# A change to a kernel

A Trainium2 kernel in Tile. Each change is traced through the code before it is run; then its result is given, and at the end why.

## The inputs

From the reference program:

~~~python
D_MODEL = 1024
BATCH = 1
SEQ = 2048
DEPTH = 1
DEC_BATCH = 8
DEC_SEQ = 4
PAST_LEN = 16384
PAGE_SIZE = 128
D_POOL = D_MODEL // 4
POOL_WINDOWS = (2, 4, 8, 16)
N_POOL_GROUPS = len(POOL_WINDOWS)
POOL_GW = D_POOL // N_POOL_GROUPS
POOL_CTX = max(POOL_WINDOWS) - 1
D_RNN = D_MODEL // 2
RG_BLOCKS = 8
RG_BW = D_RNN // RG_BLOCKS
RNN_CONV = 4
RG_C = 8.0
XA_HEADS = 4
XA_HEAD_DIM = 64
D_XA = XA_HEADS * XA_HEAD_DIM
D_MIX = D_POOL + D_RNN + D_XA
D_IN = D_POOL + 2 * D_RNN + D_XA
N_MEM = 256
D_FF = 3 * D_MODEL
FFN_CONV = 3
EPS = 1e-6
kernel_name = "hybrid_pool_rglru_xattn_convffn_step"
~~~

The reference program's inputs, by name, type and shape:

~~~text
x_prompt: float32 [1, 2048, 1024]
x_sample: float32 [8, 4, 1024]
mem_prompt: float32 [1, 256, 1024]
state_pool: float32 [1, 8, 15, 256]
state_rnn_conv: float32 [1, 8, 3, 512]
state_rnn_h: float32 [1, 8, 512]
state_ffn_conv: float32 [1, 8, 2, 3072]
cache_mem_k: float32 [1, 8, 256, 4, 64]
cache_mem_v: float32 [1, 8, 256, 4, 64]
g_mix_norm: float32 [1, 1024]
w_in: float32 [1, 1024, 1536]
w_pool: float32 [1, 4, 64, 64]
pool_scale: float32 [1, 256]
rnn_conv_w: float32 [1, 4, 512]
rnn_conv_b: float32 [1, 512]
w_rg_a: float32 [1, 8, 64, 64]
b_rg_a: float32 [1, 512]
w_rg_x: float32 [1, 8, 64, 64]
b_rg_x: float32 [1, 512]
rg_lambda: float32 [1, 512]
g_mem_norm: float32 [1, 1024]
w_mem_k: float32 [1, 1024, 256]
w_mem_v: float32 [1, 1024, 256]
g_mix_out: float32 [1, 1024]
w_out: float32 [1, 1024, 1024]
g_ffn_norm: float32 [1, 1024]
w_ff_gate: float32 [1, 1024, 3072]
w_ff_up: float32 [1, 1024, 3072]
ffn_conv_w: float32 [1, 3, 3072]
ffn_conv_b: float32 [1, 3072]
w_ff_down: float32 [1, 3072, 1024]
g_final: float32 [1024]
~~~

## The kernel

This version passes the check below.

~~~python
from contextlib import ExitStack
import concourse.bass as bass
import concourse.tile as tile
from concourse import mybir
from concourse.masks import make_identity
from concourse._compat import with_exitstack
F32 = mybir.dt.float32
F32R = mybir.dt.float32r
I32 = mybir.dt.int32
AF = mybir.ActivationFunctionType
ALU = mybir.AluOpType
AX = mybir.AxisListType
P = 128
KD = 8
EPS = 1e-6
SEQ = 2048
NB = 8
NT = 4
ND = NB * NT
NMEM = 256
NF = 24
NCOL = [344, 344, 348, 348, 348, 348]
TOK = [(86, 4)] * 2 + [(116, 3)] * 4
COFF = [0, 344, 688, 1036, 1384, 1732]
NS = 6
NBLK = 3
WMAX = 348
PC = {}
_o = 0
for _n, _w in (("g_mix", 8), ("g_ffn", 8), ("g_fin", 8), ("g_mem", 8), ("g_out", 8), ("pscale", 2),
               ("rcw", 16), ("rcb", 4), ("ba", 4), ("bx", 4), ("lam", 4), ("fcw", 72), ("fcb", 24)):
    PC[_n] = _o
    _o += _w
NPC = _o
@with_exitstack
def hybrid_kernel(ctx: ExitStack, tc: tile.TileContext, I, O):
    nc = tc.nc
    V = nc.vector
    S = nc.scalar
    G = nc.gpsimd
    T = nc.tensor
    cp = ctx.enter_context(tc.tile_pool(name="cp", bufs=1))
    wp = ctx.enter_context(tc.tile_pool(name="wp", bufs=1, reuse_waits="tile"))
    dr = ctx.enter_context(tc.tile_pool(name="dr", bufs=1, space=bass.MemoryType.DRAM))
    ctx.enter_context(tc.manual_schedule(engines={mybir.EngineType.SP}))
    class Weave:
        def __init__(self):
            self.t = 0.0
            self.bg = []
        def add(self, gen, delay=0.0):
            self.bg.append([self.t + delay, gen])
        def tick(self, dt):
            self.t += dt
            for it in list(self.bg):
                if it[0] <= self.t:
                    self.step(it)
                    break
        def step(self, it):
            try:
                cost, wait = next(it[1])
                self.t += cost
                it[0] = self.t + wait
            except StopIteration:
                self.bg.remove(it)
        def drain(self):
            while self.bg:
                it = min(self.bg, key=lambda z: z[0])
                self.t = max(self.t, it[0])
                self.step(it)
    pv = cp.tile([P, NPC], F32, name="pv")
    S.dma_start(out=pv, in_=I["pv"])
    ident = cp.tile([P, P], F32, name="ident")
    make_identity(nc, ident)
    ones = cp.tile([P, 3], F32, name="ones")
    V.memset(ones[:, 0:1], 1.0 / 1024)
    V.memset(ones[:, 1:2], 1.0 / 512)
    V.memset(ones[:, 2:3], 1.0 / 256)
    bd_src = I["bd"].rearrange("p (c j) -> p c j", c=10)
    halo = cp.tile([P, NF, 2], F32, name="halo")
    def pcol(name, j):
        return pv[:, PC[name] + j:PC[name] + j + 1]
    lam = pv[:, PC["lam"]:PC["lam"] + 4]
    sp = cp.tile([P, 6, 4], F32, name="sp")
    nl, ab, yy, zz, z2, pp = (sp[:, i, :] for i in range(6))
    V.tensor_scalar(out=nl, in0=lam, scalar1=-1.0, scalar2=None, op0=ALU.mult)
    V.tensor_tensor(out=ab, in0=lam, in1=nl, op=ALU.max)
    S.activation(out=yy, in_=ab, func=AF.Exp, scale=-1.0)
    V.tensor_scalar(out=zz, in0=yy, scalar1=2.0, scalar2=None, op0=ALU.add)
    V.reciprocal(out=zz, in_=zz)
    V.tensor_tensor(out=zz, in0=zz, in1=yy, op=ALU.mult)
    V.tensor_tensor(out=z2, in0=zz, in1=zz, op=ALU.mult)
    V.tensor_scalar(out=pp, in0=z2, scalar1=1.0 / 17, scalar2=None, op0=ALU.mult)
    for c in (15, 13, 11, 9, 7, 5, 3):
        V.scalar_tensor_tensor(out=pp, in0=pp, scalar=1.0 / c, in1=z2, op0=ALU.add, op1=ALU.mult)
    V.scalar_tensor_tensor(out=pp, in0=pp, scalar=1.0, in1=zz, op0=ALU.add, op1=ALU.mult)
    V.tensor_scalar(out=nl, in0=nl, scalar1=0.0, scalar2=8.0, op0=ALU.max, op1=ALU.mult)
    sc8 = cp.tile([P, 4], F32, name="sc8")
    V.scalar_tensor_tensor(out=sc8, in0=pp, scalar=16.0, in1=nl, op0=ALU.mult, op1=ALU.add)
    def split(hi, lo, src):
        S.activation(out=hi, in_=src, func=AF.Copy)
        V.tensor_tensor(out=lo, in0=src, in1=hi.bitcast(F32), op=ALU.subtract)
    def load_w(src, name):
        st = wp.tile([P, 1024], F32, tag="stg", bufs=3, name="st_" + name)
        nc.sync.dma_start(out=st, in_=src)
        hi = wp.tile([P, 1024], F32R, tag="w", bufs=16, name="h_" + name)
        lo = wp.tile([P, 1024], F32R, tag="w", bufs=16, name="l_" + name)
        split(hi, lo, st)
        return hi, lo
    def rsqrt(rs, v, th):
        V.tensor_scalar(out=rs.bitcast(I32), in0=v.bitcast(I32), scalar1=-0.5, scalar2=1597463007.0,
                        op0=ALU.mult, op1=ALU.add)
        for _ in range(3):
            V.scalar_tensor_tensor(out=th, in0=rs, scalar=-0.5, in1=rs, op0=ALU.mult, op1=ALU.mult)
            V.tensor_tensor(out=th, in0=th, in1=v, op=ALU.mult)
            V.scalar_tensor_tensor(out=rs, in0=th, scalar=1.5, in1=rs, op0=ALU.add, op1=ALU.mult)
    def rms_stat(sq_list, one, tj, J, st, rs, name):
        m = len(sq_list) * J
        for h, L in enumerate(sq_list):
            for j in range(J):
                for i, q in enumerate(L):
                    T.matmul(st[:tj, 400 + h * J + j:401 + h * J + j], q[:, j * tj:(j + 1) * tj],
                             ones[:, one:one + 1], start=(i == 0), stop=(i == len(L) - 1))
        vv = cp.tile([P, 8], F32, tag="vv", bufs=2, name="vv" + name)
        th = cp.tile([P, 8], F32, tag="th", bufs=2, name="th" + name)
        V.tensor_scalar(out=vv[:tj, :m], in0=st[:tj, 400:400 + m], scalar1=EPS, scalar2=None, op0=ALU.add)
        rsqrt(rs[:tj, :m], vv[:tj, :m], th[:tj, :m])
    def rms_bcast(rs, H, n, tj, J, st, out):
        for h in range(H):
            for j in range(J):
                T.transpose(st[:, h, j * tj:(j + 1) * tj],
                            rs[:tj, h * J + j:h * J + j + 1].to_broadcast([tj, P]), ident[:tj, :tj])
        S.activation(out=out, in_=st[:, 0:H, 0:n], func=AF.Copy)
    def rms(sq_list, one, n, tj, J, st, out, name):
        rs = cp.tile([P, 8], F32, tag="rs", bufs=2, name="rs" + name)
        rms_stat(sq_list, one, tj, J, st[:, 0, :], rs, name)
        rms_bcast(rs, len(sq_list), n, tj, J, st, out)
    def mix_tile(b, grp):
        return dr.tile([P, 4, 2, NCOL[2 * b]], F32, name=f"mix{grp}{b}")
    mix_r = [mix_tile(b, "r") for b in range(NBLK)]
    mix_p = [mix_tile(b, "p") for b in range(NBLK)]
    xs = I["x"]
    def x_src(s):
        return xs[:, COFF[s] * 8:(COFF[s] + NCOL[s]) * 8].rearrange("p (k t) -> p k t", k=8)
    ps_cm = tc.tile_pool(name="ps", bufs=1, space=bass.MemoryType.PSUM, reuse_waits="tile")
    ps = ps_cm.__enter__()
    xp_cm = tc.tile_pool(name="xp", bufs=1, reuse_waits="tile")
    xp = xp_cm.__enter__()
    rsx = cp.tile([P, NS, 4], F32, name="rsx")
    XT = {}
    def psA(name):
        return ps.tile([P, 2, 512], F32, tag="A", bufs=2, name=name)
    def psC(name):
        return ps.tile([P, 512], F32, tag="C", bufs=4, name=name)
    def prep(src, n, g, name, parts=2):
        x = xp.tile([P, 8, n], F32, tag="x", bufs=1, name="x" + name)
        hi = xp.tile([P, 8, n], F32R, tag="xh", bufs=2, name="xh" + name)
        lo = xp.tile([P, 8, n], F32R, tag="xl", bufs=2, name="xl" + name)
        w = KD // parts
        for h in range(parts):
            nc.sync.dma_start(out=x[:, w * h:w * h + w, :], in_=src[:, w * h:w * h + w, :])
            for k in range(w * h, w * h + w):
                S.activation(out=hi[:, k, :], in_=x[:, k, :], func=AF.Copy, scale=pcol(g, k))
                V.scalar_tensor_tensor(out=lo[:, k, :], in0=x[:, k, :], scalar=pcol(g, k), in1=hi[:, k, :].bitcast(F32),
                                       op0=ALU.mult, op1=ALU.subtract)
        return x, hi, lo
    def proj2(w0, w1, x, n, name, wv):
        pt = psA(name)
        for j, (wh, wl) in enumerate((w0, w1)):
            for k in range(KD):
                ks = slice(k * P, (k + 1) * P)
                T.matmul(pt[:, j, 0:n], wh[:, ks], x[1][:, k, :], start=(k == 0), stop=False)
                T.matmul(pt[:, j, 0:n], wh[:, ks], x[2][:, k, :], start=False, stop=False)
                T.matmul(pt[:, j, 0:n], wl[:, ks], x[1][:, k, :], start=False, stop=(k == KD - 1))
                wv.tick(0.45)
        return pt
    def bcn(rb, p0, n):
        return rb[:, None, p0:n].to_broadcast([P, 2, n - p0])
    def g_stat(sq_list, one, tj, J, rs, name):
        rms_stat([sq_list], one, tj, J, psC("st" + name), rs, name)
        yield 0.11 * J * len(sq_list), 4.0
    def g_bcast(rs, n, tj, J, rb, name):
        st = psC("bc" + name)
        for j in range(J):
            T.transpose(st[:, j * tj:(j + 1) * tj], rs[:tj, j:j + 1].to_broadcast([tj, P]), ident[:tj, :tj])
        S.activation(out=rb, in_=st[:, 0:n], func=AF.Copy)
        yield 0.1 * J, 1.0
    def g_mix(o, nch, sqn, one, s, dst, g0, name):
        n = NCOL[s]
        tj, J = TOK[s]
        S.activation(out=sqn, in_=o, func=AF.Square)
        w = nch
        while w > 1:
            w //= 2
            G.tensor_tensor(out=sqn[:, 0:w, :], in0=sqn[:, 0:w, :], in1=sqn[:, w:2 * w, :], op=ALU.add)
        yield 0.0, 2.0 + 1.2 * nch
        rs = cp.tile([P, 8], F32, tag="rs", bufs=2, name="rs" + name)
        yield from g_stat([sqn[:, 0, :]], one, tj, J, rs, name)
        rb = xp.tile([P, n], F32, tag="rb2", bufs=1, name="rb" + name)
        yield from g_bcast(rs, n, tj, J, rb, name)
        for c in range(nch):
            V.scalar_tensor_tensor(out=o[:, c, :], in0=o[:, c, :], scalar=pcol("g_out", g0 + c), in1=rb,
                                   op0=ALU.mult, op1=ALU.mult)
        G.dma_start(out=dst, in_=o)
    with tc.tile_pool(name="rp", bufs=1, reuse_waits="tile") as rp, \
            tc.manual_schedule(engines={mybir.EngineType.PE}):
        wv = Weave()
        def tmp(name, shape):
            return rp.tile(shape, F32, tag="tmp", bufs=6, name=name)
        def squares(x, n, name):
            l = []
            for h in range(2):
                sq = rp.tile([P, 4, n], F32, tag="sq", bufs=2, name=f"sq{h}{name}")
                S.activation(out=sq, in_=x[:, 4 * h:4 * h + 4, :], func=AF.Square)
                G.tensor_tensor(out=sq[:, 0:2, :], in0=sq[:, 0:2, :], in1=sq[:, 2:4, :], op=ALU.add)
                G.tensor_tensor(out=sq[:, 0, :], in0=sq[:, 0, :], in1=sq[:, 1, :], op=ALU.add)
                l.append(sq[:, 0, :])
            return l
        def new_rb(name):
            return xp.tile([P, WMAX], F32, tag="rb", bufs=2, name="rb" + name)
        RB = {}
        def g_norm(x, s, name):
            n = NCOL[s]
            tj, J = TOK[s]
            l = squares(x, n, name)
            yield 0.0, 10.0
            yield from g_stat(l, 0, tj, J, rsx[:, s, :], name)
            RB[s] = new_rb(name)
            yield from g_bcast(rsx[:, s, :], n, tj, J, RB[s][:, 0:n], name)
        wkv = []
        msrc = I["mem"].rearrange("p (k t) -> p k t", k=8)
        mx = prep(msrc, NMEM, "g_mem", "m", 4)
        for i in range(4):
            wkv.append(load_w(I["wkv"][:, i * 1024:(i + 1) * 1024], f"wkv{i}"))
        rsm = cp.tile([P, 2], F32, name="rsm")
        msq = squares(mx[0], NMEM, "m")
        xq = {0: prep(x_src(0), NCOL[0], "g_mix", "r0")}
        wr = [load_w(I["w_in"][2 + c], f"wr{c}") for c in range(2)]
        wv.add(g_norm(xq[0][0], 0, "r0"), 13.0)
        pt = psA("pkv")
        for k in range(KD):
            wh, wl = wkv[k // 2]
            ks = slice((k % 2) * 512, (k % 2) * 512 + 512)
            for mc in range(2):
                ms = slice(mc * P, (mc + 1) * P)
                T.matmul(pt[:, mc, :], mx[1][:, k, ms], wh[:, ks], start=(k == 0), stop=False)
                T.matmul(pt[:, mc, :], mx[1][:, k, ms], wl[:, ks], start=False, stop=False)
                T.matmul(pt[:, mc, :], mx[2][:, k, ms], wh[:, ks], start=False, stop=(k == KD - 1))
            wv.tick(1.3)
        kv = xp.tile([P, 2, 512], F32, name="kv")
        kT = xp.tile([P, 2, NMEM], F32, name="kT")
        def g_kv(pt):
            yield from g_stat(msq, 0, 128, 2, rsm, "m")
            for mc in range(2):
                S.activation(out=kv[:, mc, :], in_=pt[:, mc, :], func=AF.Copy, scale=rsm[:, mc:mc + 1])
            G.dma_start(out=O["kv"], in_=kv.rearrange("p c f -> p (c f)"))
            yield 0.0, 5.0
            for pr in range(2):
                pk = psC(f"pkT{pr}")
                for mc in range(2):
                    T.transpose(pk[:, mc * P:(mc + 1) * P], kv[:, mc, pr * P:(pr + 1) * P], ident)
                S.activation(out=kT[:, pr, :], in_=pk[:, 0:NMEM], func=AF.Copy)
            yield 0.5, 0.0
        wv.add(g_kv(pt))
        bdg = rp.tile([P, 8, P], F32, name="bdg")
        S.dma_start(out=bdg, in_=bd_src[:, 2:10, :])
        h_prev = rp.tile([P, 4], F32, name="hcar")
        V.memset(h_prev, 0.0)
        h0 = rp.tile([P, 4, NB], F32, name="h0")
        S.dma_start(out=h0, in_=I["h0"].rearrange("p (c b) -> p c b", c=4))
        xrd = rp.tile([P, 4, NB, 7], F32, name="xrd")
        S.dma_start(out=xrd, in_=I["conv"].rearrange("p (c b t) -> p c b t", c=4, b=NB))
        wr += [load_w(I["w_in"][2 + c], f"wr{c}") for c in range(2, 8)]
        xr_prev = {}
        def t0(z):
            return z[:, :, 0:ND].rearrange("p c (b t) -> p c b t", t=NT)[:, :, :, 0]
        def g_gates(s, c2, n, st):
            xc, r, ii = st["xc"], st["r"], st["i"]
            dec = s == 0
            for c in (2 * c2, 2 * c2 + 1):
                for d, (dst, bias) in enumerate(((r, "ba"), (ii, "bx"))):
                    pg = psC(f"pg{s}{c}{d}")
                    T.matmul(pg[:, 0:n], bdg[:, 4 * d + c, :], xc[:, c, :], start=True, stop=True)
                    S.activation(out=dst[:, c, :], in_=pg[:, 0:n], func=AF.Sigmoid, bias=pcol(bias, c))
                V.tensor_scalar(out=r[:, c, :], in0=r[:, c, :], scalar1=sc8[:, c:c + 1], scalar2=None, op0=ALU.mult)
                yield 1.2, 2.0
            if c2 == 1:
                th, a = st["th"], st["a"] = tmp(f"th{s}", [P, 4, n]), tmp(f"a{s}", [P, 4, n])
                S.activation(out=th, in_=r, func=AF.Tanh)
                S.activation(out=a, in_=r, func=AF.Exp, scale=-1.0)
                S.activation(out=r, in_=a, func=AF.Square)
                V.scalar_tensor_tensor(out=th, in0=r, scalar=1.0, in1=th, op0=ALU.add, op1=ALU.mult)
                S.activation(out=th, in_=th, func=AF.Sqrt)
                G.tensor_tensor(out=ii, in0=ii, in1=xc, op=ALU.mult)
                V.tensor_tensor(out=ii, in0=ii, in1=th, op=ALU.mult)
                if dec:
                    d0 = rp.tile([P, 4, NB], F32, name="d0")
                    V.tensor_tensor(out=d0, in0=t0(a), in1=h0, op=ALU.mult)
                    V.tensor_tensor(out=t0(ii), in0=t0(ii), in1=d0, op=ALU.add)
                    V.memset(t0(a), 0.0)
        for s in range(NS):
            n = NCOL[s]
            dec = s == 0
            p0 = ND if dec else 0
            npr = n - p0
            b, hb = divmod(s, 2)
            x = xq.pop(s)
            if s + 1 < NS:
                xq[s + 1] = prep(x_src(s + 1), NCOL[s + 1], "g_mix", f"r{s + 1}")
                if s:
                    wv.add(g_norm(xq[s + 1][0], s + 1, f"r{s + 1}"), 3.0)
            st = {k: tmp(f"{k}{s}", [P, 4, n]) for k in ("xc", "r", "i")}
            xc = st["xc"]
            for c2 in range(2):
                pt = proj2(wr[2 * c2], wr[2 * c2 + 1], x, n, f"pr{s}{c2}", wv)
                if s == 0 and c2 == 0:
                    while s not in RB:
                        wv.tick(0.5)
                    wv.add(g_norm(xq[1][0], 1, "r1"), 3.0)
                rb = RB[s]
                xr = rp.tile([P, 2, 3 + WMAX], F32, tag="xr", bufs=3, name=f"xr{s}{c2}")
                if dec:
                    V.memset(xr[:, :, 0:3], 0.0)
                else:
                    V.tensor_copy(xr[:, :, 0:3], xr_prev[c2])
                V.tensor_tensor(out=xr[:, :, 3:3 + npr], in0=pt[:, :, p0:n], in1=bcn(rb, p0, n), op=ALU.mult)
                if dec:
                    for j in range(2):
                        V.tensor_tensor(out=xrd[:, 2 * c2 + j, :, 3:7],
                                        in0=pt[:, j, 0:ND].rearrange("p (b t) -> p b t", t=NT),
                                        in1=rb[:, 0:ND].rearrange("p (b t) -> p b t", t=NT), op=ALU.mult)
                xr_prev[c2] = xr[:, :, npr:npr + 3]
                for j in range(2):
                    c = 2 * c2 + j
                    V.tensor_scalar(out=xc[:, c, p0:n], in0=xr[:, j, 3:3 + npr], scalar1=pcol("rcw", 4 * c + 3),
                                    scalar2=pcol("rcb", c), op0=ALU.mult, op1=ALU.add)
                    for i in range(3):
                        V.scalar_tensor_tensor(out=xc[:, c, p0:n], in0=xr[:, j, i:i + npr],
                                               scalar=pcol("rcw", 4 * c + i), in1=xc[:, c, p0:n],
                                               op0=ALU.mult, op1=ALU.add)
                    if dec:
                        xcd = xc[:, c, 0:ND].rearrange("p (b t) -> p b t", t=NT)
                        V.tensor_scalar(out=xcd, in0=xrd[:, c, :, 3:7], scalar1=pcol("rcw", 4 * c + 3),
                                        scalar2=pcol("rcb", c), op0=ALU.mult, op1=ALU.add)
                        for i in range(3):
                            V.scalar_tensor_tensor(out=xcd, in0=xrd[:, c, :, i:i + NT],
                                                   scalar=pcol("rcw", 4 * c + i), in1=xcd,
                                                   op0=ALU.mult, op1=ALU.add)
                wv.add(g_gates(s, c2, n, st), 4.0)
            g = tmp(f"g{s}", [P, 4, n])
            for c2 in range(2):
                pt = proj2(wr[4 + 2 * c2], wr[5 + 2 * c2], x, n, f"pq{s}{c2}", wv)
                V.tensor_tensor(out=g[:, 2 * c2:2 * c2 + 2, :], in0=pt[:, :, 0:n], in1=bcn(rb, 0, n), op=ALU.mult)
            while "a" not in st:
                wv.tick(0.5)
            S.activation(out=g, in_=g, func=AF.Gelu_apprx_tanh)
            a, ii = st["a"], st["i"]
            for c in range(4):
                V.tensor_tensor_scan(out=xc[:, c, p0:n], data0=a[:, c, p0:n], data1=ii[:, c, p0:n],
                                     initial=h_prev[:, c:c + 1], op0=ALU.mult, op1=ALU.add)
                if dec:
                    V.tensor_tensor_scan(out=xc[:, c, 0:ND], data0=a[:, c, 0:ND], data1=ii[:, c, 0:ND],
                                         initial=0.0, op0=ALU.mult, op1=ALU.add)
            V.tensor_copy(h_prev, xc[:, :, n - 1])
            if dec:
                hs = rp.tile([P, 4, NB], F32, name="hs")
                V.tensor_copy(hs, xc[:, :, 0:ND].rearrange("p c (b t) -> p c b t", t=NT)[:, :, :, NT - 1])
                G.dma_start(out=O["h_s"], in_=hs.rearrange("p c b -> p (c b)"))
                G.dma_start(out=O["conv_s"], in_=xrd.rearrange("p c b t -> p (c b t)"))
            if s == NS - 1:
                cpo = rp.tile([P, 4, 3], F32, name="cpo")
                for c2 in range(2):
                    V.tensor_copy(cpo[:, 2 * c2:2 * c2 + 2, :], xr_prev[c2])
                G.dma_start(out=O["h_p"], in_=h_prev)
                G.dma_start(out=O["conv_p"], in_=cpo.rearrange("p c t -> p (c t)"))
            V.tensor_tensor(out=g, in0=g, in1=xc, op=ALU.mult)
            wv.add(g_mix(g, 4, st["th"], 1, s, mix_r[b][:, :, hb, :], 2, f"o{s}"), 8.0)
        wv.drain()
    with tc.tile_pool(name="pp", bufs=1, reuse_waits="tile") as rp, \
            tc.manual_schedule(engines={mybir.EngineType.PE}):
        wv = Weave()
        def tmp(name, shape):
            return rp.tile(shape, F32, tag="tmp", bufs=2, name=name)
        wq = [load_w(I["w_in"][c], f"wq{c}") for c in (10, 11)]
        xq = {0: prep(x_src(0), NCOL[0], "g_mix", "p0")}
        wq += [load_w(I["w_in"][c], f"wq{c}") for c in (0, 1)]
        def cache(nm):
            l = []
            for i in range(4):
                t = wp.tile([P, 2, 2, NMEM], F32, tag="w", bufs=16, name=f"{nm}{i}")
                nc.sync.dma_start(out=t, in_=I[nm][:, i * 1024:(i + 1) * 1024].rearrange(
                    "p (b c m) -> p b c m", b=2, c=2))
                l.append(t)
            return l
        lo_, hi_ = slice(0, 64), slice(64, 128)
        def half(h):
            return slice(64 * (h % 2), 64 * (h % 2) + 64)
        def g_pool(s, n, npr, p0, df):
            b, hb = divmod(s, 2)
            op = rp.tile([P, 2, n], F32, tag="ox", bufs=3, name=f"op{s}")
            for ch in range(2):
                pP = psC(f"pP{s}{ch}")
                T.matmul(pP[:, 0:n], bdp[:, ch, :], df[:, ch, :], start=True, stop=True)
                S.activation(out=op[:, ch, :], in_=pP[:, 0:n], func=AF.Copy, scale=pcol("pscale", ch))
                yield 0.6, 0.0
            yield from g_mix(op, 2, tmp(f"sqp{s}", [P, 2, n]), 2, s, mix_p[b][:, 0:2, hb, :], 0, f"p{s}")
        def softmax(sv, e, m4, w, nh):
            for v, i in sv:
                V.tensor_reduce(out=m4[:w, i:i + v.shape[1]], in_=v, op=ALU.max, axis=AX.X)
            V.tensor_scalar(out=m4[:w, 0:nh], in0=m4[:w, 0:nh], scalar1=-0.125, scalar2=None, op0=ALU.mult)
            for v, i in sv:
                for h in range(v.shape[1]):
                    S.activation(out=e[:w, i + h, :], in_=v[:, h, :], func=AF.Exp, bias=m4[:w, i + h:i + h + 1],
                                 scale=0.125, accum_out=m4[:w, 4 + i + h:5 + i + h])
            V.reciprocal(out=m4[:w, 8:8 + nh], in_=m4[:w, 4:4 + nh])
            for h in range(nh):
                V.tensor_scalar(out=e[:w, h, :], in0=e[:w, h, :], scalar1=m4[:w, 8 + h:9 + h], scalar2=None,
                                op0=ALU.mult)
        def g_attn(s, n, npr, p0, q):
            b, hb = divmod(s, 2)
            PT = rp.tile([P, 2, 4, WMAX], F32, tag="PT", bufs=1, name=f"PT{s}")
            ox = rp.tile([P, 2, n], F32, tag="ox", bufs=3, name=f"ox{s}")
            aw = 104 if p0 else 116
            es = {}
            def score(j):
                c0 = j * aw
                w = min(aw, npr - c0)
                sv = []
                for hh in range(2):
                    pS = psC(f"pS{s}{j}{hh}").rearrange("p (c m) -> p c m", c=2)
                    for c in range(2):
                        T.matmul(pS[:w, c, :], q[half(hh), c, p0 + c0:p0 + c0 + w], kT[half(hh), c, :],
                                 start=True, stop=True)
                    sv.append((pS[:w], 2 * hh))
                e = rp.tile([P, 4, NMEM], F32, tag="e", bufs=2, name=f"e{s}{j}")
                m4 = rp.tile([P, 12], F32, tag="m4", bufs=3, name=f"m4{s}{j}")
                softmax(sv, e, m4, w, 4)
                es[j] = (e, c0, w)
            def transp(j):
                e, c0, w = es[j]
                for mc in range(2):
                    pT = psC(f"pT{s}{j}{mc}")
                    for h in range(4):
                        T.transpose(pT[:, h * w:(h + 1) * w], e[:w, h, mc * P:(mc + 1) * P], ident[:w, :w])
                    V.tensor_copy(PT[:, mc, :, c0:c0 + w], pT[:, 0:4 * w].rearrange("p (h t) -> p h t", h=4))
            score(0)
            yield 1.5, 0.0
            score(1)
            yield 1.5, 5.5
            transp(0)
            yield 0.9, 0.0
            score(2)
            yield 1.5, 1.0
            transp(1)
            yield 0.9, 5.5
            transp(2)
            yield 0.9, 1.5
            for c in range(2):
                pV = psC(f"pV{s}{c}")
                for mc in range(2):
                    for hh in range(2):
                        T.matmul(pV[half(hh), 0:npr], kv[:, mc, 256 + c * P + hh * 64:320 + c * P + hh * 64],
                                 PT[:, mc, 2 * hh + c, 0:npr], start=(mc == 0), stop=(mc == 1))
                S.activation(out=ox[:, c, p0:n], in_=pV[:, 0:npr], func=AF.Copy)
                yield 2.2, 0.0
            if p0:
                yield from g_dec(q, ox)
            yield from g_mix(ox, 2, tmp(f"sqx{s}", [P, 2, n]), 2, s, mix_p[b][:, 2:4, hb, :], 6, f"x{s}")
        def g_dec(q, ox):
            qd = q[:, :, 0:ND].rearrange("p c (b t) -> p c b t", t=NT)
            qf = []
            for hb2 in range(2):
                qz = tmp(f"qz{hb2}", [P, 4 * 272 + 64])
                G.memset(qz, 0.0)
                qv = qz[:, 64 * hb2:64 * hb2 + 1088].rearrange("p (b c m) -> p b c m", b=4, c=2)
                for hh in range(2):
                    for c in range(2):
                        V.tensor_copy(qv[half(hh), :, c, 4 * hh:4 * hh + 4], qd[half(hh), c, 4 * hb2:4 * hb2 + 4])
                qf.append(qz)
            yield 0.0, 4.0
            pS = psC("pSd")
            for i in range(2 * NB):
                T.matmul(pS[:, 0:NMEM], qf[i // 8][:, (i % 8) * P:(i % 8 + 1) * P], kc[i // 4][:, i // 2 % 2, i % 2, :],
                         start=(i == 0), stop=(i == 2 * NB - 1))
            e = rp.tile([P, 4, NMEM], F32, tag="e", bufs=2, name="ed")
            m4 = rp.tile([P, 12], F32, tag="m4", bufs=3, name="m4d")
            softmax([(pS[:, None, 0:NMEM], 0)], e, m4, P, 1)
            yield 6.5, 3.5
            pT = psC("pTd")
            for mc in range(2):
                T.transpose(pT[:, mc * P:(mc + 1) * P], e[:, 0, mc * P:(mc + 1) * P], ident)
            V.tensor_copy(e[:, 1, :], pT[:, 0:NMEM])
            yield 0.2, 1.5
            pV = psC("pVd")
            for bb in range(NB):
                for c in range(2):
                    for mc in range(2):
                        T.matmul(pV[:, (c * NB + bb) * 8:(c * NB + bb) * 8 + 8],
                                 vc[bb // 2][:, bb % 2, mc, c * P:(c + 1) * P],
                                 e[:, 1, mc * P + bb * 16 + c * 8:mc * P + bb * 16 + c * 8 + 8],
                                 start=(mc == 0), stop=(mc == 1))
            pvv = pV[:, 0:16 * NB].rearrange("p (c b h t) -> p c b h t", c=2, b=NB, h=2)
            for hh in range(2):
                for c in range(2):
                    V.tensor_copy(ox[half(hh), c, 0:ND].rearrange("p (b t) -> p b t", t=NT), pvv[half(hh), c, :, hh, :])
            yield 2.0, 0.0
        u_prev = None
        for s in range(NS):
            n = NCOL[s]
            tj, J = TOK[s]
            dec = s == 0
            p0 = ND if dec else 0
            npr = n - p0
            rb = new_rb(f"p{s}")
            for _ in g_bcast(rsx[:, s, :], n, tj, J, rb[:, 0:n], f"p{s}"):
                pass
            if s + 1 < NS:
                xq[s + 1] = prep(x_src(s + 1), NCOL[s + 1], "g_mix", f"p{s + 1}")
            x = xq.pop(s)
            q = rp.tile([P, 2, WMAX], F32, tag="q", bufs=2, name=f"q{s}")
            pt = proj2(wq[0], wq[1], x, n, f"pq{s}", wv)
            V.tensor_tensor(out=q[:, :, 0:n], in0=pt[:, :, 0:n], in1=bcn(rb, 0, n), op=ALU.mult)
            if dec:
                kc, vc = cache("kc"), cache("vc")
            wv.add(g_attn(s, n, npr, p0, q), 1.8)
            u = rp.tile([P, 2, 15 + WMAX], F32, tag="u", bufs=2, name=f"u{s}")
            if s == 0:
                V.memset(u[:, :, 0:15], 0.0)
            else:
                V.tensor_copy(u[:, :, 0:15], u_prev)
            u_prev = u[:, :, npr:npr + 15]
            pt = proj2(wq[2], wq[3], x, n, f"pu{s}", wv)
            V.tensor_tensor(out=u[:, :, 15:15 + npr], in0=pt[:, :, p0:n], in1=bcn(rb, p0, n), op=ALU.mult)
            wa = rp.tile([P, 2, 15 + WMAX], F32, tag="wa", bufs=1, name=f"wa{s}")
            wb = rp.tile([P, 2, 15 + WMAX], F32, tag="wb", bufs=1, name=f"wb{s}")
            df = rp.tile([P, 2, n], F32, tag="df", bufs=1, name=f"df{s}")
            if s == 0:
                invw = rp.tile([P, 2], F32, name="invw")
                for ch in range(2):
                    for hf in range(2):
                        V.memset(invw[64 * hf:64 * hf + 64, ch:ch + 1], 1.0 / (2 << (2 * ch + hf)))
                icnt = rp.tile([P, 2, 15], F32, name="icnt")
                S.dma_start(out=icnt, in_=I["icnt"].rearrange("p (c t) -> p c t", c=2))
                upd = rp.tile([P, 2, NB, 19], F32, name="upd")
                S.dma_start(out=upd, in_=I["pool"].rearrange("p (c b t) -> p c b t", c=2, b=NB))
                bdp = rp.tile([P, 2, P], F32, name="bdp")
                S.dma_start(out=bdp, in_=bd_src[:, 0:2, :])
            e_ = 15 + npr
            G.tensor_tensor(out=wa[:, :, 1:e_], in0=u[:, :, 1:e_], in1=u[:, :, 0:e_ - 1], op=ALU.add)
            G.tensor_tensor(out=wb[:, 1, 3:e_], in0=wa[:, 1, 3:e_], in1=wa[:, 1, 1:e_ - 2], op=ALU.add)
            G.tensor_tensor(out=wb[hi_, 0, 3:e_], in0=wa[hi_, 0, 3:e_], in1=wa[hi_, 0, 1:e_ - 2], op=ALU.add)
            G.tensor_tensor(out=wa[:, 1, 7:e_], in0=wb[:, 1, 7:e_], in1=wb[:, 1, 3:e_ - 4], op=ALU.add)
            G.tensor_tensor(out=wb[hi_, 1, 15:e_], in0=wa[hi_, 1, 15:e_], in1=wa[hi_, 1, 7:e_ - 8], op=ALU.add)
            for ch in range(2):
                for sl, ww in ((lo_, wa), (hi_, wb)):
                    V.scalar_tensor_tensor(out=df[sl, ch, p0:n], in0=ww[sl, ch, 15:e_], scalar=invw[sl, ch:ch + 1],
                                           in1=u[sl, ch, 15:e_], op0=ALU.mult, op1=ALU.subtract)
                    if s == 0:
                        V.tensor_tensor(out=ww[sl, ch, 15:30], in0=ww[sl, ch, 15:30], in1=icnt[sl, ch, :], op=ALU.mult)
                        V.tensor_tensor(out=df[sl, ch, p0:p0 + 15], in0=ww[sl, ch, 15:30], in1=u[sl, ch, 15:30],
                                        op=ALU.subtract)
            if dec:
                for ch in range(2):
                    V.tensor_tensor(out=upd[:, ch, :, 15:19], in0=pt[:, ch, 0:ND].rearrange("p (b t) -> p b t", t=NT),
                                    in1=rb[:, 0:ND].rearrange("p (b t) -> p b t", t=NT), op=ALU.mult)
                wc = rp.tile([P, 2, NB, 19], F32, tag="wa", bufs=1, name="wc")
                wd = rp.tile([P, 2, NB, 19], F32, tag="wb", bufs=1, name="wd")
                G.tensor_tensor(out=wc[:, :, :, 1:19], in0=upd[:, :, :, 1:19], in1=upd[:, :, :, 0:18], op=ALU.add)
                G.tensor_tensor(out=wd[:, 1, :, 3:19], in0=wc[:, 1, :, 3:19], in1=wc[:, 1, :, 1:17], op=ALU.add)
                G.tensor_tensor(out=wd[hi_, 0, :, 3:19], in0=wc[hi_, 0, :, 3:19], in1=wc[hi_, 0, :, 1:17], op=ALU.add)
                G.tensor_tensor(out=wc[:, 1, :, 7:19], in0=wd[:, 1, :, 7:19], in1=wd[:, 1, :, 3:15], op=ALU.add)
                G.tensor_tensor(out=wd[hi_, 1, :, 15:19], in0=wc[hi_, 1, :, 15:19], in1=wc[hi_, 1, :, 7:11], op=ALU.add)
                for ch in range(2):
                    for sl, ww in ((lo_, wc), (hi_, wd)):
                        V.scalar_tensor_tensor(out=df[sl, ch, 0:ND].rearrange("p (b t) -> p b t", t=NT),
                                               in0=ww[sl, ch, :, 15:19], scalar=invw[sl, ch:ch + 1],
                                               in1=upd[sl, ch, :, 15:19], op0=ALU.mult, op1=ALU.subtract)
                G.dma_start(out=O["pool_s"], in_=upd.rearrange("p c b t -> p (c b t)"))
            if s == NS - 1:
                upo = rp.tile([P, 2, 15], F32, name="upo")
                V.tensor_copy(upo, u_prev)
                G.dma_start(out=O["pool_p"], in_=upo.rearrange("p c t -> p (c t)"))
            wv.add(g_pool(s, n, npr, p0, df), 9.0)
        wv.drain()
    xp_cm.__exit__(None, None, None)
    ps_cm.__exit__(None, None, None)
    with tc.tile_pool(name="fp", bufs=1, reuse_waits="tile") as fp, \
            tc.tile_pool(name="psf", bufs=2, space=bass.MemoryType.PSUM, reuse_waits="tile") as psf:
        def psA(name):
            return psf.tile([P, 2, 512], F32, tag="A", name=name)
        def psB(name):
            return psf.tile([P, 2, 512], F32, tag="B", name=name)
        def act_pair(name, n):
            hi = fp.tile([P, 8, 2, n], F32R, tag="ah", bufs=1, name="h" + name)
            lo = fp.tile([P, 8, 2, n], F32R, tag="al", bufs=1, name="l" + name)
            return hi, lo
        def small(tag, bufs, n, name, dt=F32):
            return fp.tile([P, 2, n], dt, tag=tag, bufs=bufs, name=name)
        def acc3(pt, w, ks, a, n, k, nk):
            for i, (w_, a_) in enumerate(((w[0], a[0]), (w[0], a[1]), (w[1], a[0]))):
                for h in range(2):
                    T.matmul(pt[:, h, 0:n], w_[:, ks], a_[h], start=(k == 0 and i == 0), stop=(k == nk - 1 and i == 2))
        def ks_(k):
            return slice(k * P, (k + 1) * P)
        def square_sum(d, y, ss, n, name):
            if d == 0:
                S.activation(out=ss, in_=y[:, d], func=AF.Square)
                return None
            sq = small("xn", 2, n, f"sqf{name}{d}")
            S.activation(out=sq, in_=y[:, d], func=AF.Square)
            if d < KD - 1:
                G.tensor_tensor(out=ss, in0=ss, in1=sq, op=ALU.add)
            return sq
        def norm(ss, sq, n, tj, J, name):
            rb = small("rbf", 1, n, "rbf" + name)
            rms([[ss[:, h, :], sq[:, h, :]] for h in range(2)], 0, n, tj, J, psB("sf" + name), rb, "f" + name)
            return rb
        def make_down(f, w, hp, y, n, tj, J, b):
            last_f = f == NF - 1
            ss = small("ssum", 2, n, f"sn{b}") if last_f else None
            steps = []
            keep = {}
            def step(d):
                pt = psB(f"pd{b}_{f}_{d}")
                acc3(pt, w, ks_(d), [[z[:, h, :] for h in range(2)] for z in hp], n, 0, 1)
                V.tensor_tensor(out=y[:, d], in0=pt[:, :, 0:n], in1=y[:, d], op=ALU.add)
                if last_f:
                    keep["sq"] = square_sum(d, y, ss, n, f"n{b}")
                    S.activation(out=y[:, d], in_=y[:, d], func=AF.Copy, scale=pcol("g_fin", d))
            def fin():
                rb = norm(ss, keep["sq"], n, tj, J, f"n{b}")
                for k in range(KD):
                    eng = V if b == NBLK - 1 and k % 4 != 3 else G
                    eng.tensor_tensor(out=y[:, k], in0=y[:, k], in1=rb, op=ALU.mult)
                    o0 = COFF[2 * b] * 8 + k * 2 * n
                    (nc.sync if b == NBLK - 1 else G).dma_start(out=O["y"][:, o0:o0 + 2 * n],
                                                               in_=y[:, k].rearrange("p h t -> p (h t)"))
            for d in range(KD):
                steps.append(lambda d=d: step(d))
            if last_f:
                steps.append(fin)
            return steps
        down_q = []
        for b in range(NBLK):
            n = NCOL[2 * b]
            tj, J = TOK[2 * b]
            dec = b == 0
            p0 = ND if dec else 0
            nn = 2 * n
            npr = nn - p0
            mix = act_pair(f"m{b}", n)
            y = fp.tile([P, 8, 2, n], F32, tag="y", bufs=2, name=f"y{b}")
            wo = [load_w(I["w_out"][0], f"wo{b}0")]
            for k in range(KD):
                st = wp.tile([P, 2, n], F32, tag="stg", bufs=3, name=f"sm{b}{k}")
                src = mix_r[b][:, k - 2] if 2 <= k < 6 else mix_p[b][:, k if k < 2 else k - 4]
                nc.sync.dma_start(out=st, in_=src)
                split(mix[0][:, k], mix[1][:, k], st)
            wo.append(load_w(I["w_out"][1], f"wo{b}1"))
            for h in range(2):
                nc.sync.dma_start(out=y[:, :, h, :], in_=x_src(2 * b + h))
            if b == 0:
                dctx = fp.tile([P, NF, NB, 6], F32, name="dctx")
                nc.sync.dma_start(out=dctx, in_=I["ffn"].rearrange("p (f b t) -> p f b t", f=NF, b=NB))
            ssum = small("ssum", 2, n, f"ss{b}")
            for d in range(KD):
                if d > 1:
                    wo.append(load_w(I["w_out"][d], f"wo{b}{d}"))
                pt = psA(f"po{b}{d}")
                for k in range(KD):
                    acc3(pt, wo[d], ks_(k), [[z[:, k, h, :] for h in range(2)] for z in mix], n, k, KD)
                V.tensor_tensor(out=y[:, d], in0=pt[:, :, 0:n], in1=y[:, d], op=ALU.add)
                sq = square_sum(d, y, ssum, n, f"a{b}")
            act = act_pair(f"a{b}", n)
            rb = norm(ssum, sq, n, tj, J, f"a{b}")
            for k in range(KD):
                t = small("xn", 2, n, f"xn{b}{k}")
                V.scalar_tensor_tensor(out=t, in0=y[:, k], scalar=pcol("g_ffn", k), in1=rb, op0=ALU.mult, op1=ALU.mult)
                split(act[0][:, k], act[1][:, k], t)
            av = [[[z[:, k, h, :] for h in range(2)] for z in act] for k in range(KD)]
            while down_q:
                down_q.pop(0)()
            for f in range(NF):
                wg = load_w(I["w_gate"][f], f"wg{b}_{f}")
                wu = load_w(I["w_up"][f], f"wu{b}_{f}")
                wd = load_w(I["w_down"][f], f"wd{b}_{f}")
                fill = f < NF - 1 or b == NBLK - 1
                gt = fp.tile([P, 2 + nn], F32, tag="gt", bufs=1, name=f"gt{b}_{f}")
                if not dec:
                    G.tensor_copy(gt[:, 0:2], halo[:, f, :])
                pg = psA(f"pg{b}_{f}")
                for k in range(KD):
                    acc3(pg, wg, ks_(k), av[k], n, k, KD)
                    if fill and k in (3, 5, 7) and down_q:
                        down_q.pop(0)()
                S.activation(out=gt[:, 2:2 + nn].rearrange("p (h t) -> p h t", h=2), in_=pg[:, :, 0:n], func=AF.Copy)
                G.tensor_copy(halo[:, f, :], gt[:, nn:nn + 2])
                cv = fp.tile([P, nn], F32, tag="cv", bufs=1, name=f"cv{b}_{f}")
                V.tensor_scalar(out=cv, in0=gt[:, 2:2 + nn], scalar1=pcol("fcw", 3 * f + 2), scalar2=None, op0=ALU.mult)
                for i in range(2):
                    c0 = p0 + 2 - i if dec else 0
                    V.scalar_tensor_tensor(out=cv[:, c0:nn], in0=gt[:, c0 + i:nn + i], scalar=pcol("fcw", 3 * f + i),
                                           in1=cv[:, c0:nn], op0=ALU.mult, op1=ALU.add)
                if dec:
                    G.tensor_copy(dctx[:, f, :, 2:6], gt[:, 2:2 + ND].rearrange("p (b t) -> p b t", t=NT))
                    cvd = cv[:, 0:ND].rearrange("p (b t) -> p b t", t=NT)
                    for i in range(2):
                        V.scalar_tensor_tensor(out=cvd, in0=dctx[:, f, :, i:i + NT], scalar=pcol("fcw", 3 * f + i),
                                               in1=cvd, op0=ALU.mult, op1=ALU.add)
                S.activation(out=cv, in_=cv, func=AF.Gelu_apprx_tanh, bias=pcol("fcb", f))
                pu = psA(f"pu{b}_{f}")
                for k in range(KD):
                    acc3(pu, wu, ks_(k), av[k], n, k, KD)
                    if fill and k in (0, 1, 3, 5, 7) and down_q:
                        down_q.pop(0)()
                while fill and down_q:
                    down_q.pop(0)()
                hp = (small("hh", 2, n, f"hh{b}_{f}", F32R), small("hl", 2, n, f"hl{b}_{f}", F32R))
                cv2 = cv.rearrange("p (h t) -> p h t", h=2)
                V.tensor_tensor(out=cv2, in0=pu[:, :, 0:n], in1=cv2, op=ALU.mult)
                split(hp[0], hp[1], cv2)
                down_q += make_down(f, wd, hp, y, n, tj, J, b)
            if dec:
                G.dma_start(out=O["ffn_s"], in_=dctx.rearrange("p f b t -> p (f b t)"))
        G.dma_start(out=O["ffn_p"], in_=halo.rearrange("p f t -> p (f t)"))
        while down_q:
            down_q.pop(0)()
_OUTS = {"y": 2080 * 8, "pool_p": 30, "conv_p": 12, "h_p": 4, "ffn_p": 48, "kv": 1024,
         "pool_s": 2 * NB * 19, "conv_s": 4 * NB * 7, "h_s": 4 * NB, "ffn_s": NF * NB * 6}
def _chunks(w):
    k, n = w.shape
    return w.reshape(k // P, P, n // P, P).transpose(2, 1, 0, 3).reshape(n // P, P, k)
def _pack(inp):
    import numpy as np
    f = {k: np.asarray(v) for k, v in inp.items()}
    d = {}
    xT = np.concatenate([f["x_sample"].reshape(ND, -1), f["x_prompt"].reshape(SEQ, -1)], axis=0).T
    d["x"] = np.concatenate([xT[:, o:o + n].reshape(8, P, n).transpose(1, 0, 2).reshape(P, 8 * n)
                             for o, n in zip(COFF, NCOL)], axis=1)
    d["mem"] = f["mem_prompt"].reshape(NMEM, -1).T.reshape(8, P, NMEM).transpose(1, 0, 2).reshape(P, 8 * NMEM)
    d["w_in"] = _chunks(f["w_in"][0])
    d["w_out"] = _chunks(f["w_out"][0])
    d["w_gate"] = _chunks(f["w_ff_gate"][0])
    d["w_up"] = _chunks(f["w_ff_up"][0])
    d["w_down"] = f["w_ff_down"][0].reshape(NF, P, 1024)
    wkv = np.concatenate([f["w_mem_k"][0], f["w_mem_v"][0]], axis=1)
    d["wkv"] = wkv.reshape(8, P, 512).transpose(1, 0, 2).reshape(P, 4096)
    def cols(v):
        return v.reshape(-1, P).T
    def cols_t(w):
        t, c = w.shape
        return w.reshape(t, c // P, P).transpose(2, 1, 0).reshape(P, -1)
    d["pv"] = np.concatenate([
        cols(f["g_mix_norm"]), cols(f["g_ffn_norm"]), cols(f["g_final"]), cols(f["g_mem_norm"]), cols(f["g_mix_out"]),
        cols(f["pool_scale"]), cols_t(f["rnn_conv_w"][0]), cols(f["rnn_conv_b"]), cols(f["b_rg_a"]), cols(f["b_rg_x"]),
        cols(f["rg_lambda"]), cols_t(f["ffn_conv_w"][0]), cols(f["ffn_conv_b"])], axis=1)
    bd = np.zeros((P, 10, P), f["w_pool"].dtype)
    for base, w in ((0, f["w_pool"][0]), (2, f["w_rg_a"][0]), (6, f["w_rg_x"][0])):
        for i in range(w.shape[0]):
            o = 64 * (i % 2)
            bd[o:o + 64, base + i // 2, o:o + 64] = w[i]
    d["bd"] = bd.reshape(P, 10 * P)
    def ctx_t(s, t):
        b, t0, c = s.shape
        z = np.zeros((P, c // P, b, t0 + t), s.dtype)
        z[..., :t0] = s.reshape(b, t0, c // P, P).transpose(3, 2, 0, 1)
        return z.reshape(P, -1)
    d["pool"] = ctx_t(f["state_pool"][0], NT)
    d["conv"] = ctx_t(f["state_rnn_conv"][0], NT)
    d["ffn"] = ctx_t(f["state_ffn_conv"][0], NT)
    d["h0"] = f["state_rnn_h"][0].reshape(NB, 4, P).transpose(2, 1, 0).reshape(P, -1)
    d["kc"] = f["cache_mem_k"][0].transpose(0, 2, 3, 1).reshape(NB, 2, P, NMEM).transpose(2, 0, 1, 3).reshape(P, -1)
    d["vc"] = f["cache_mem_v"][0].reshape(NB, 2, P, 256).transpose(2, 0, 1, 3).reshape(P, -1)
    ic = np.zeros((P, 2, 15), np.float32)
    for ch in range(2):
        for hf in range(2):
            for t in range(15):
                ic[64 * hf:64 * hf + 64, ch, t] = 1.0 / min(t + 1, 2 << (2 * ch + hf))
    d["icnt"] = ic.reshape(P, 30)
    return {k: np.ascontiguousarray(v) for k, v in d.items()}
def kernel(**inputs):
    import numpy as np
    import concourse.bacc as _bacc
    from concourse.bass_utils import run_bass_kernel_spmd as _run
    nc = _bacc.Bacc("TRN2", target_bir_lowering=False, num_devices=1)
    arrays, I, O = {}, {}, {}
    for k, a in _pack(inputs).items():
        arrays[f"in_{k}_dram"] = a
        I[k] = nc.dram_tensor(f"in_{k}_dram", a.shape, mybir.dt.from_np(a.dtype), kind="ExternalInput").ap()
    for k, w in _OUTS.items():
        O[k] = nc.dram_tensor(f"out_{k}_dram", (P, w), F32, kind="ExternalOutput").ap()
    with tile.TileContext(nc) as tc:
        hybrid_kernel(tc, I, O)
    r = _run(nc, [arrays], core_ids=[0])
    o = {k: np.asarray(r.results[0][f"out_{k}_dram"]) for k in _OUTS}
    yT = np.empty((1024, 2080), np.float32)
    for b in range(NBLK):
        n = NCOL[2 * b]
        c0 = COFF[2 * b]
        blk = o["y"][:, c0 * 8:(c0 + 2 * n) * 8].reshape(P, 8, 2 * n)
        yT[:, c0:c0 + 2 * n] = blk.transpose(1, 0, 2).reshape(1024, 2 * n)
    y = np.ascontiguousarray(yT.T)
    def back(a, c, rest):
        a = a.reshape((P, c) + rest)
        a = np.moveaxis(a, (0, 1), (-1, -2))
        return np.ascontiguousarray(a.reshape(a.shape[:-2] + (c * P,)))
    kv = o["kv"].reshape(P, 2, 512).transpose(1, 0, 2).reshape(NMEM, 512)
    pool_s = back(o["pool_s"], 2, (NB, 19))[:, 4:]
    conv_s = back(o["conv_s"], 4, (NB, 7))[:, 4:]
    ffn_s = back(o["ffn_s"], NF, (NB, 6))[:, 4:]
    return (y[ND:].reshape(1, SEQ, 1024), y[:ND].reshape(NB, NT, 1024),
            back(o["pool_p"], 2, (15,))[None, None], back(o["conv_p"], 4, (3,))[None, None],
            back(o["h_p"], 4, ())[None, None], back(o["ffn_p"], NF, (2,))[None, None],
            np.ascontiguousarray(kv[:, :256]).reshape(1, 1, NMEM, 4, 64),
            np.ascontiguousarray(kv[:, 256:]).reshape(1, 1, NMEM, 4, 64),
            np.ascontiguousarray(pool_s)[None], np.ascontiguousarray(conv_s)[None],
            back(o["h_s"], 4, (NB,))[None], np.ascontiguousarray(ffn_s)[None])
~~~

## The check

Each version is built for the chip and then run in the instruction-level simulator with its race detector on. The run must end, and the outputs must be finite and agree with the reference within bounds. A version can fail by a data race, a semaphore race, a deadlock, NaN or inf, wrong values, a read of memory that it has not written, or a refusal by the build. The simulator fills memory that was never written with NaN and refuses most reads of bytes that still belong to an earlier tile. Tile gives a tile its slot at its first write; tiles of one tag take their slots in the order in which the code first writes them, while other ready work may be reordered; a deadlock over slots is found when the kernel is built.

## Change 1, to the kernel above

~~~diff
--- before.py
+++ after.py
@@ -43,6 +43,7 @@
     wp = ctx.enter_context(tc.tile_pool(name="wp", bufs=1, reuse_waits="tile"))
     dr = ctx.enter_context(tc.tile_pool(name="dr", bufs=1, space=bass.MemoryType.DRAM))
     ctx.enter_context(tc.manual_schedule(engines={mybir.EngineType.SP}))
+    GD, AD = 7.0, 7.5
     class Weave:
         def __init__(self):
             self.t = 0.0
@@ -54,6 +55,12 @@
             for it in list(self.bg):
                 if it[0] <= self.t:
                     self.step(it)
+                    break
+        def finish(self, gen):
+            for it in self.bg:
+                if it[1] is gen:
+                    while it in self.bg:
+                        self.step(it)
                     break
         def step(self, it):
             try:
@@ -151,18 +158,24 @@
         return ps.tile([P, 2, 512], F32, tag="A", bufs=2, name=name)
     def psC(name):
         return ps.tile([P, 512], F32, tag="C", bufs=4, name=name)
-    def prep(src, n, g, name, parts=2):
+    def g_prep(st, src, n, g, name, parts=2, wait=1.2):
         x = xp.tile([P, 8, n], F32, tag="x", bufs=1, name="x" + name)
         hi = xp.tile([P, 8, n], F32R, tag="xh", bufs=2, name="xh" + name)
         lo = xp.tile([P, 8, n], F32R, tag="xl", bufs=2, name="xl" + name)
+        st += [x, hi, lo]
         w = KD // parts
         for h in range(parts):
             nc.sync.dma_start(out=x[:, w * h:w * h + w, :], in_=src[:, w * h:w * h + w, :])
-            for k in range(w * h, w * h + w):
-                S.activation(out=hi[:, k, :], in_=x[:, k, :], func=AF.Copy, scale=pcol(g, k))
-                V.scalar_tensor_tensor(out=lo[:, k, :], in0=x[:, k, :], scalar=pcol(g, k), in1=hi[:, k, :].bitcast(F32),
-                                       op0=ALU.mult, op1=ALU.subtract)
-        return x, hi, lo
+        for k in range(KD):
+            S.activation(out=hi[:, k, :], in_=x[:, k, :], func=AF.Copy, scale=pcol(g, k))
+            V.scalar_tensor_tensor(out=lo[:, k, :], in0=x[:, k, :], scalar=pcol(g, k), in1=hi[:, k, :].bitcast(F32),
+                                   op0=ALU.mult, op1=ALU.subtract)
+            yield 0.0, wait
+    def prep(*args):
+        st = []
+        for _ in g_prep(st, *args):
+            pass
+        return st
     def proj2(w0, w1, x, n, name, wv):
         pt = psA(name)
         for j, (wh, wl) in enumerate((w0, w1)):
@@ -305,7 +318,9 @@
             b, hb = divmod(s, 2)
             x = xq.pop(s)
             if s + 1 < NS:
-                xq[s + 1] = prep(x_src(s + 1), NCOL[s + 1], "g_mix", f"r{s + 1}")
+                xq[s + 1] = []
+                wv.add(g_prep(xq[s + 1], x_src(s + 1), NCOL[s + 1], "g_mix", f"r{s + 1}", 2, 2.0))
+                wv.tick(0.0)
                 if s:
                     wv.add(g_norm(xq[s + 1][0], s + 1, f"r{s + 1}"), 3.0)
             st = {k: tmp(f"{k}{s}", [P, 4, n]) for k in ("xc", "r", "i")}
@@ -345,7 +360,7 @@
                             V.scalar_tensor_tensor(out=xcd, in0=xrd[:, c, :, i:i + NT],
                                                    scalar=pcol("rcw", 4 * c + i), in1=xcd,
                                                    op0=ALU.mult, op1=ALU.add)
-                wv.add(g_gates(s, c2, n, st), 4.0)
+                wv.add(g_gates(s, c2, n, st), GD)
             g = tmp(f"g{s}", [P, 4, n])
             for c2 in range(2):
                 pt = proj2(wr[4 + 2 * c2], wr[5 + 2 * c2], x, n, f"pq{s}{c2}", wv)
@@ -445,13 +460,13 @@
             score(0)
             yield 1.5, 0.0
             score(1)
-            yield 1.5, 5.5
+            yield 1.5, AD
             transp(0)
             yield 0.9, 0.0
             score(2)
             yield 1.5, 1.0
             transp(1)
-            yield 0.9, 5.5
+            yield 0.9, AD
             transp(2)
             yield 0.9, 1.5
             for c in range(2):
@@ -514,7 +529,8 @@
             for _ in g_bcast(rsx[:, s, :], n, tj, J, rb[:, 0:n], f"p{s}"):
                 pass
             if s + 1 < NS:
-                xq[s + 1] = prep(x_src(s + 1), NCOL[s + 1], "g_mix", f"p{s + 1}")
+                xq[s + 1] = []
+                wv.add(g_prep(xq[s + 1], x_src(s + 1), NCOL[s + 1], "g_mix", f"p{s + 1}", 2, 1.5))
             x = xq.pop(s)
             q = rp.tile([P, 2, WMAX], F32, tag="q", bufs=2, name=f"q{s}")
             pt = proj2(wq[0], wq[1], x, n, f"pq{s}", wv)
~~~

### Trace

1. The hunks, in order.
 - `GD, AD = 7.0, 7.5`: two Python constants.
 - `Weave.finish(gen)`: a new method. `tick` keeps its loop and `break`.
 - `prep` becomes the generator `g_prep` (tags x with 1 slot, xh and xl with 2 each). It issues all DMAs on its first step and one chunk k of hi/lo per step. A wrapper `prep` runs it to the end.
 - Recurrent loop: `xq[s + 1] = []`, then `wv.add(g_prep(..., 2, 2.0))` and `wv.tick(0.0)`.
 - `g_gates` delay 4.0 to GD; two waits in `g_attn` 5.5 to AD.
 - Pool loop: `g_prep(..., 2, 1.5)` is added to the weave, with no tick.

2. Wrapper: does `prep(msrc, NMEM, "g_mem", "m", 4)` keep its meaning? `g_prep(st, *args)` puts 4 in `parts`. The list holds x, hi, lo, so `mx[0]`, `x[1]` and `x[2]` index as before. All halves are loaded before the chunk loop. This closes.

3. What must hold: matmuls in `proj2` read `x[1][:, k, :]` and `x[2][:, k, :]`. Chunk k is written only when step k+1 of `g_prep` runs. Tile orders a read after writes that the code has already issued, so all 8 steps must run before the matmuls that use them. `finish` would force that, but no printed line calls it. Everything therefore rests on the weave's clock. One tick steps at most one item, the first ready one in list order.

4. Recurrent s=0. Before the loop t=10.4 and the list is [norm0@13, kv@10.4]. After the add, `wv.tick(0.0)` steps kv, not g_prep (t=10.62). Does `xq[1][0]` then fail? At s=0 the `if s:` line is skipped. The next tick (11.07) starts g_prep r1. By the end of the `while s not in RB` loop (t about 28.6) seven steps have run, so `xq[1][0]` exists. Step 8 runs at 29.05, far before s=1. x r1 takes the single x slot only after the readers of x r0, squares included; those need no later SP load.

5. Recurrent s=1. The s=0 iteration ends at t=56.28 with only g_mix@64.28 in the list, so `wv.tick(0.0)` does start g_prep r2, and `xq[2][0]` is valid. Its steps run at about 56.28, 58.53, 60.78, 63.03, 65.28, 67.53, 70.89 and 73.88; the iteration ends at 91.68. Middle trips repeat this with J=3; s=5 adds no prep. This phase closes.

6. Does GD=7.0 upset the 6 tmp slots? At s=1 the last step of g_mix(0), by which g and th are both free, runs in the ninth tick of pq10. That is before the write of g1 and before th1 and a1. PE therefore meets g_mix's statistic and broadcast before anything that needs the freed slots. No cycle appears.

7. Pool phase s=0, t=0, list [P1@0], where Pn is g_prep for pn. P1 steps at .45, 2.25, 4.05, 5.85, 7.65, about 10.95, 13.35 and 15.15. Complete; s=0 ends near 17.4 with attn0@20.4 and pool0@26.4.

8. Pool s=1: list [attn0, pool0, P2], attn1 added later. P2 now stands behind two older items. Its steps fall at 17.85, 19.65, 23.85, 26.1, 29.1, 30.9, 35.54 and 42.59. The eighth lands in tick 13 of the 16 in the second `proj2`. Complete with three ticks to spare. The last tick runs the decode scores (cost 6.5), so t=51.94.

9. Pool s=2: list [attn0@55.44, P2@44.09, attn1@52.04, pool1@60.94, P3@51.94]. Does P3 get eight ticks of 32? First `proj2`:
 - tick 1: P2 ends;
 - ticks 2-3: attn1 transp(0), score(2);
 - tick 4: attn0 decode transposes;
 - tick 5: attn1 transp(1);
 - ticks 6-7: attn0 decode PV, then its g_mix square;
 - ticks 8-10: pool1, three steps;
 - tick 11 (63.59): P3 step 1;
 - ticks 12-14: nothing ready; tick 15: attn0 statistic; tick 16: attn1 transp(2), t=67.18.

 Second `proj2`, attn2@68.98 now listed:
 - tick 1 pool1 statistic, tick 2 P3 step 2, tick 3 attn1 PV, tick 4 attn0 broadcast, tick 5 attn1 PV;
 - tick 6 attn0 ends, tick 7 attn1 square, tick 8 pool1 broadcast, tick 9 P3 step 3, tick 10 attn2 score(0);
 - tick 11 pool1 ends, tick 12 P3 step 4, tick 13 attn1 statistic, tick 14 attn2 score(1), tick 15 (82.69) P3 step 5, tick 16 nothing ready.

 At t=83.14 only chunks 0 to 4 of hi and lo p3 are written.

10. `x = xq.pop(s)` succeeds, and the list was filled at step 1. The list is [attn1@84.29, P3@84.19, attn2@89.74, pool2@92.14, P4@83.14]. In `proj2` with j=0, each k issues its matmuls and then ticks:
 - after k=0 (83.59): P4 step 1; after k=1: nothing;
 - after k=2 (84.49): attn1 broadcast, t=84.79;
 - after k=3 (85.24): P3 step 6, chunk 5, next at 86.74;
 - after k=4 (85.69): P4 step 2;
 - k=5 finds its chunk written; after it (86.14) attn1 ends;
 - k=6: `T.matmul(pt[:, j, 0:n], wh[:, ks], x[1][:, k, :]...)` reads `hi[:, 6, :]`, which no issued line has written. k=7 follows after 86.59, also before 86.74.

11. Is this sensitive to rounding? One doubtful comparison exists (attn0 at 9.0 in pool s=0), and it moves one step by one tick. P3 ends s=2 three steps short, so a one-tick shift is unlikely to heal it. Pool s=4 and s=5 carry the same crowding.

12. What does that read see? hi p3 took its xh slot at its first chunk write. The bytes of chunk 6 in that slot were last written by hi p1, and under hi p3 they were never written. The write of chunk 6 comes later in code, so Tile can only order it after the matmul. P4's load waits for P3's remaining readers, and those wait on matmuls already placed, so no cycle of waits is seen ahead of the read.

13. Weighing: the recurrent phase, the tmp slots and the wrapper hold. The certain fault is in the pool phase at s=3, where P3 is starved by older weave items and nothing finishes it. The forecast is a refused read of unwritten bytes of hi p3 that still carry the earlier tile's data. Wrong values would follow only if that read were let through.

Verdict before the run: it reads memory that it has not written, or goes out of bounds (chance of passing: 4 in 100).

### Result

The version read memory that it had not written, or went out of bounds.

~~~text
RuntimeError: Attempt to read data for sbuf tensor xhp3_3244 (id: 265) accessed memory that's potentially conflicting with
  - xhp1_2549 (line 163, id: 204)
~~~

## Trying a fix

Steps 10 and 12 found this. The tensor read, xhp3_3244 (id 265), is hi p3, and the conflicting xhp1_2549 (line 163, id 204) is hi p1 in the same xh slot. The repair must finish the generator of s before its matmuls, in both loops.

~~~diff
--- before.py
+++ after.py
@@ -317,8 +317,11 @@
             npr = n - p0
             b, hb = divmod(s, 2)
+            if s:
+                wv.finish(gp)
             x = xq.pop(s)
             if s + 1 < NS:
                 xq[s + 1] = []
-                wv.add(g_prep(xq[s + 1], x_src(s + 1), NCOL[s + 1], "g_mix", f"r{s + 1}", 2, 2.0))
+                gp = g_prep(xq[s + 1], x_src(s + 1), NCOL[s + 1], "g_mix", f"r{s + 1}", 2, 2.0)
+                wv.add(gp)
                 wv.tick(0.0)
                 if s:
@@ -529,7 +532,10 @@
             for _ in g_bcast(rsx[:, s, :], n, tj, J, rb[:, 0:n], f"p{s}"):
                 pass
+            if s:
+                wv.finish(gp)
             if s + 1 < NS:
                 xq[s + 1] = []
-                wv.add(g_prep(xq[s + 1], x_src(s + 1), NCOL[s + 1], "g_mix", f"p{s + 1}", 2, 1.5))
+                gp = g_prep(xq[s + 1], x_src(s + 1), NCOL[s + 1], "g_mix", f"p{s + 1}", 2, 1.5)
+                wv.add(gp)
             x = xq.pop(s)
             q = rp.tile([P, 2, WMAX], F32, tag="q", bufs=2, name=f"q{s}")
~~~

Each `finish` issues the remaining chunks before `proj2`, so every hi and lo read follows its write; a completed generator is skipped. In the pool phase the order of weave steps shifts. At s=3 attn3's second score precedes attn2's `transp(2)`, so its e tile waits while two of the four C slots stay held. The other two serve the statistic and the transposes, so no cycle is expected. A slot deadlock elsewhere is the remaining risk. Chance of passing: 85 in 100.

The patched version passed the check.

The pass confirms the forecast: no slot deadlock appeared, and the patched version was not run on a chip. The patch cures the fault by issuing every remaining chunk before `proj2`. It gives up some spreading: chunks still pending at the head of a trip are issued together. By the trace the recurrent steps complete by themselves, so `finish` there is a safeguard, and no run tested that hunk alone.

## Why change 1 failed

The rule: Tile orders a read only after writes already issued, and by the stated check most reads of bytes that still belong to an earlier tile, this one included, are refused. Before the change `prep` protected these lines by issuing every chunk at once. A chip would be harmed: by the code, the later write waits behind the matmul, which would multiply p1's chunk.

The trace in hindsight. The verdict was right. Steps 9, 10 and 12 decided it in what they conclude, and the message confirms the tile pair. It names no chunk, so that chunk 6 was the one refused is likely.

False numbers:
- Step 4: "(t=10.62)" is 10.84, as `g_stat` costs 0.11·2·2=0.44. Hence step 5's "ends at t=56.28" is 56.50, and the other times of steps 4 and 5 after it are 0.22 too low as well, save the two in the next line.
- Step 5: "70.89 and 73.88" are 70.00 and 72.45, because g_prep precedes g_norm in the list.
- Step 7: the comparison at 9.0 fails in floating point (the ticks sum to 9.0, the due time is 9.000000000000002), so P1's last three steps fall at 9.45, 11.85 and 14.25, and "attn0@20.4" is 21.3.
- Step 8: P2 makes only seven steps in s=1, which ends at 46.34, not 51.94. Its eighth runs in tick 2 of s=2, still before k=7 reads that chunk.
- Step 9: "At t=83.14" is 81.52. P3's five steps fall at 64.49, 66.29, 70.32, 78.67 and 81.52; pool1's statistic costs 0.44, as s=1 has J=4.
- Step 10: "attn1@84.29" is 81.77. P3 step 6 runs after k=2 (84.81) and step 7 is due at 86.31, while the tick before k=6 is at 86.16.

The step order in steps 8 to 10 differs from the trace, and every time that those steps print from step 8's 23.85 on is false with it. So step 11's "moves one step by one tick" is false too; P3 still has five steps when s=3 begins. Nor is its doubtful comparison the only one: in pool s=1 a tick also lands on attn1's due time, 30.90. The crowding that step 11 names at s=4 and s=5 is covered by `finish` in the patched version.

To carry over. When a producer that ran whole is split into steps taken by a clocked scheduler, check that some line forces its last step before the first consumer is issued; otherwise count the ticks for every trip, including items queued ahead of it.
